# Mixture-of-experts MLP kernel: start-up work (constants, first x loads, casts, first transposes, bias layout) moved out of the hand-synchronised section into scheduler-managed code

A Trainium2 kernel in Tile, reviewed for correctness before it was run.

## The reference

~~~python
import numpy as np
def setup_inputs():
    n_experts, capacity, hidden, expert_hidden = 8, 256, 512, 2048
    return {
        "x": np.random.randn(n_experts, capacity, hidden).astype(np.float32),
        "w1": np.random.randn(n_experts, hidden, expert_hidden).astype(np.float32),
        "w2": np.random.randn(n_experts, expert_hidden, hidden).astype(np.float32),
        "b1": np.random.randn(n_experts, expert_hidden).astype(np.float32),
        "b2": np.random.randn(n_experts, hidden).astype(np.float32),
    }
def reference(x: np.ndarray, w1: np.ndarray, w2: np.ndarray,
              b1: np.ndarray, b2: np.ndarray) -> np.ndarray:
    h = np.matmul(x, w1) + b1[:, np.newaxis, :]
    h = np.maximum(h, 0)
    return (np.matmul(h, w2) + b2[:, np.newaxis, :]).astype(np.float32)
import numpy as _np_drawn
_drawn = setup_inputs
def setup_inputs():
    _np_drawn.random.seed(5911908)
    return _drawn()
~~~

## The kernel before

This version passed the check below.

~~~python
from contextlib import ExitStack
import concourse.bass as bass
import concourse.tile as tile
from concourse import bass_utils, mybir
from concourse._compat import with_exitstack
@with_exitstack
def kernel_body(
    ctx: ExitStack,
    tc: tile.TileContext,
    x: bass.AP,
    w1: bass.AP,
    w2: bass.AP,
    b1: bass.AP,
    b2: bass.AP,
    out: bass.AP,
):
    nc = tc.nc
    fp32 = mybir.dt.float32
    fp16 = mybir.dt.float16
    relu = mybir.ActivationFunctionType.Relu
    PE = mybir.EngineType.PE
    E, T, H = x.shape
    M = w1.shape[2]
    P = 128
    nTB = T // P
    nKC = H // P
    nJ = M // P
    half = nJ // 2
    B = 32
    nB = P // B
    LAG = 3
    NW = 3
    NPH = 4
    GROUPS = {0: 4, 4: 2}
    HALVED = (E - 2, E - 1)
    X_LOADS = {2: 2, 4: 4}
    group_of = {first + i: (first, n) for first, n in GROUPS.items() for i in range(n)}
    def sbuf(name, shape, dtype):
        return ctx.enter_context(nc.sbuf_tensor(name, shape, dtype))
    def sem(name):
        return ctx.enter_context(nc.semaphore(name=name))
    ones1 = sbuf("ones1", [1, P], fp16)
    warm = sbuf("warm", [1, P], fp16)
    b2_sb = sbuf("b2_sb", [1, E * H], fp16)
    b1_rows = sbuf("b1_rows", [E * nB, M // nB], fp32)
    b1T = sbuf("b1T", [P, nJ * B + nB - 1], fp32)
    w1_sb = sbuf("w1_sb", [P, NW * nKC * M], fp16)
    w2_sb = sbuf("w2_sb", [P, NW * nJ * H], fp16)
    xT = sbuf("xT", [P, 2 * nKC * T], fp16)
    hT = sbuf("hT", [P, (LAG + 1) * nJ * T], fp16)
    x32 = [sbuf(f"x32_{e}", [P, nTB, H], fp32) for e in range(2)]
    x16 = {}
    for e in range(2):
        x16[e] = (sbuf(f"x_{e}", [P, nTB, H], fp16), 0, nTB)
    x_group = {}
    for first, n in X_LOADS.items():
        R = n * T // P
        x_group[first] = sbuf(f"x_{first}", [P, R, H], fp16)
        for i in range(n):
            x16[first + i] = (x_group[first], i * (P // n), R)
    results = {}
    for first, n in GROUPS.items():
        t = sbuf(f"out_{first}", [P, n * nTB, H], fp32)
        for i in range(n):
            results[first + i] = t
    results[E - 2], results[E - 1] = x32
    ph = ctx.enter_context(nc.psum_tensor("ph", [P, NPH, H], fp32))
    po = ctx.enter_context(nc.psum_tensor("po", [P, 2 * nTB * H], fp32))
    s_last = sem("last_stores")
    nc.vector.sem_inc(s_last, 16 * len(HALVED))
    section = ctx.enter_context(ExitStack())
    section.enter_context(tc.tile_critical(
        sync_engine=mybir.EngineType.SP, no_gpsimd_drain=True))
    landed = {}
    def load(engine, key, **kw):
        landed[key] = sem(f"d_{key}")
        engine.dma_start(**kw).then_inc(landed[key], 16)
    s_ones = sem("ones")
    s_self = sem("dve_self")
    s_b1 = sem("b1T")
    s_xT = sem("xT")
    s_ph = sem("ph")
    s_credit = sem("ph_free")
    s_po = sem("po")
    s_out = [sem(f"out{tb}") for tb in range(nTB)]
    s_go = sem("weights")
    for e in range(2):
        load(nc.sync, f"x{e}", out=x32[e][:], in_=x[e].rearrange("(p tb) h -> p tb h", tb=nTB))
    def load_x(first):
        n = X_LOADS[first]
        R = n * T // P
        load(nc.gpsimd, f"x{first}", out=x_group[first][:],
             in_=x[first : first + n].rearrange("e (p r) h -> (e p) r h", r=R))
    def load_w1(e):
        if e >= NW:
            nc.gpsimd.wait_ge(s_ph, nJ * (e - NW + 1))
        at = e % NW * nKC * M
        load(nc.gpsimd, f"w1_{e}",
             out=w1_sb[:, at : at + nKC * M].rearrange("p (kc m) -> p kc m", kc=nKC),
             in_=w1[e].rearrange("(p kc) m -> p kc m", kc=nKC))
    def load_w2(e):
        if e >= NW:
            nc.gpsimd.wait_ge(s_po, nTB * (e - NW + 1))
        dst = w2_sb[:, e % NW * nJ * H : (e % NW + 1) * nJ * H].rearrange("p (j h) -> p j h", j=nJ)
        src = w2[e].rearrange("(p j) h -> p j h", j=nJ)
        size = half if e in HALVED else nJ
        for lo in range(0, nJ, size):
            load(nc.gpsimd, f"w2_{e}_{lo}", out=dst[:, lo : lo + size], in_=src[:, lo : lo + size])
    def flush(first):
        n = GROUPS[first]
        for tb in range(nTB):
            nc.gpsimd.wait_ge(s_out[tb], first + n)
        load(nc.gpsimd, f"out{first}", in_=results[first][:],
             out=out[first : first + n].rearrange("e (p r) h -> (e p) r h", r=n * nTB))
    load_w1(0)
    load(nc.gpsimd, "b2", out=b2_sb[:],
         in_=b2.rearrange("e h -> (e h)").rearrange("(o f) -> o f", o=1))
    for s in range(1, E + LAG - 1):
        if s < E:
            if s in X_LOADS:
                load_x(s)
            load_w1(s)
        if s >= LAG:
            load_w2(s - LAG)
    load_w2(E - 1)
    tc.wait_critical_data_deps()
    for first in GROUPS:
        flush(first)
    nc.vector.sem_inc(s_last, -16 * len(HALVED))
    nc.vector.memset(ones1[:], 1.0).then_inc(s_ones, 1)
    nc.scalar.wait_ge(s_ones, 1)
    nc.scalar.activation(out=warm[:], in_=ones1[:], func=relu)
    load(nc.scalar, "b1", out=b1_rows[:], in_=b1.rearrange("e (b i) -> (e b) i", b=nB))
    def transposes(e):
        t, p0, R = x16[e]
        n = R // nTB
        if e >= 2:
            first = max(f for f in X_LOADS if f <= e)
            nc.vector.wait_ge(landed[f"x{first}"], 16)
            nc.vector.wait_ge(s_ph, nJ * (e - 1))
        mine = xT[:, e % 2 * nKC * T : (e % 2 + 1) * nKC * T].rearrange("p (kc t) -> p kc t", kc=nKC)
        last = None
        for g in range(T // R // B):
            src = t[p0 + B * g : p0 + B * (g + 1)]
            for b in range(nB):
                block = src[:, :, b * (H // nB) : (b + 1) * (H // nB)].rearrange(
                    "p (n tb) (i kc) -> p tb kc n i", tb=nTB, kc=nKC)
                dst = mine[b * B : (b + 1) * B].rearrange(
                    "p kc (tb g i n) -> p tb g kc n i", tb=nTB, i=B, n=n)
                if n == 1:
                    last = nc.vector.transpose(out=dst[:, :, g, :, 0, :], in_=block[:, :, :, 0, :])
                    continue
                for tb in range(nTB):
                    last = nc.vector.transpose(out=dst[:, tb, g], in_=block[:, tb])
        last.then_inc(s_xT, 1)
    def evict(e, tb):
        engine = nc.scalar if tb else nc.vector
        copy = nc.scalar.copy if tb else nc.vector.tensor_copy
        first, n = group_of.get(e, (e, 1))
        rows = P // n
        at = (e - first) * rows
        engine.wait_ge(s_po, nTB * e + tb + 1)
        for k in range(n):
            bank = (e % 2 * nTB + tb) * H
            last = copy(out=results[e][at : at + rows, k * nTB + tb, :],
                        in_=po[k * rows : (k + 1) * rows, bank : bank + H])
        last.then_inc(s_out[tb], 1)
    for e in range(2):
        nc.vector.wait_ge(landed[f"x{e}"], 16)
        nc.vector.tensor_copy(out=x16[e][0][:], in_=x32[e][:]).then_inc(s_self, 1)
        nc.vector.wait_ge(s_self, e + 1)
        if e == 0:
            transposes(e)
    nc.vector.wait_ge(landed["b1"], 16)
    for b in range(nB):
        last = nc.vector.transpose(
            out=b1T[b * B : (b + 1) * B, nB - 1 - b : nB - 1 - b + nJ * B],
            in_=b1_rows[:].rearrange("r (i j) -> r j i", j=nJ),
        )
    last.then_inc(s_b1, 1)
    for s in range(E + LAG):
        if s + 1 < E:
            transposes(s + 1)
        if s >= LAG:
            evict(s - LAG, 0)
    nc.scalar.wait_ge(s_b1, 1)
    for s in range(E + LAG):
        if s < E:
            split = group_of.get(s, (s, 1))[1]
            if s > LAG:
                nc.scalar.wait_ge(s_po, nTB * (s - LAG))
            for j in range(nJ):
                at = (s % (LAG + 1) * nJ + j) * T
                bias_at = j * B + s * nB + nB - 1
                nc.scalar.wait_ge(s_ph, nJ * s + j + 1)
                nc.scalar.activation(
                    out=hT[:, at : at + T].rearrange("p (tb k i) -> p tb k i", tb=nTB, k=split),
                    in_=ph[:, j % NPH, 0:T].rearrange("p (tb i k) -> p tb k i", tb=nTB, k=split),
                    func=relu,
                    bias=b1T[:, bias_at : bias_at + 1],
                    scale=1.0,
                ).then_inc(s_credit, 1)
        if s >= LAG:
            evict(s - LAG, 1)
    def go(key, n=1):
        nc.sync.wait_ge(landed[key], 16)
        nc.sync.sem_inc(s_go, n)
    def store(e, p0, p1, engine):
        dst = out[e].rearrange("(p r) h -> p r h", r=nTB)
        engine.dma_start(out=dst[p0:p1], in_=results[e][p0:p1]).then_inc(s_last, 16)
    for s in range(E + LAG):
        if s == 0:
            nc.sync.wait_ge(landed["b2"], 16)
        if s < E:
            nc.sync.wait_ge(s_xT, s + 1)
            go(f"w1_{s}")
        e = s - LAG
        if e >= 2:
            for tb in range(nTB):
                nc.sync.wait_ge(s_out[tb], e - 1)
        if e >= 0 and e not in HALVED:
            go(f"w2_{e}_0", 2)
        elif e == E - 2:
            go(f"w2_{e}_0")
            go(f"w2_{e}_{half}")
        elif e == E - 1:
            go(f"w2_{e}_0")
            for tb in range(nTB):
                nc.sync.wait_ge(s_out[tb], e)
            store(E - 2, 0, P, nc.sync)
            go(f"w2_{e}_{half}")
    for tb in range(nTB):
        nc.sync.wait_ge(s_out[tb], E)
    store(E - 1, 0, P, nc.sync)
    for first in GROUPS:
        nc.sync.wait_ge(landed[f"out{first}"], 16)
    nc.tensor.sem_inc(s_credit, NPH)
    nc.tensor.wait_ge(s_ones, 1)
    def take(s, n=1):
        nc.tensor.wait_ge(s, n).then_inc(s, -n)
    def at(value, most):
        return nc.tensor.snap(value.with_bounds(min_val=0, max_val=most))
    with nc.Fori(0, E + LAG, 1, engines=[PE]) as s:
        nc.tensor.wait_ge(s_credit, NPH)
        w_at = at(s % NW * (nKC * M), (NW - 1) * nKC * M)
        with nc.tensor.If(s < E):
            x_at = at((s & 1) * (nKC * T), nKC * T)
            take(s_go)
            with nc.Fori(w_at, w_at + nJ, half, engines=[PE]) as w_from:
                w_from = w_from.with_bounds(min_val=0, max_val=(NW - 1) * nKC * M + half)
                for j in range(half):
                    for kc in range(nKC):
                        last = nc.tensor.matmul(
                            ph[:, j % NPH, 0:T],
                            w1_sb[:, bass.ds(w_from + (kc * M + j), P, nJ)],
                            xT[:, bass.ds(x_at + kc * T, T)],
                            start=(kc == 0),
                            stop=(kc == nKC - 1),
                        )
                        if kc == 0:
                            last.wait_op(s_credit, j + 1, "sem-ge")
                    last.then_inc(s_ph, 1)
                nc.tensor.sem_inc(s_credit, -half)
        with nc.tensor.If(s >= LAG):
            b_at = at((s - LAG) * H, (E - 1) * H)
            h_at = at(((s + 1) & LAG) * (nJ * T), LAG * nJ * T)
            p_at = at(((s + 1) & 1) * (nTB * H), nTB * H)
            for lo in range(0, nJ, half):
                take(s_go)
                with nc.Fori(h_at, h_at + T, P, engines=[PE]) as h_from:
                    h_from = h_from.with_bounds(min_val=0, max_val=LAG * nJ * T + T - P)
                    o_at = at(p_at + (h_from & P) * (H // P), (2 * nTB - 1) * H)
                    bank = po[:, bass.ds(o_at, H)]
                    if lo == 0:
                        nc.tensor.matmul(bank, ones1[:], b2_sb[:, bass.ds(b_at, H)],
                                         start=True, stop=False)
                    for j in range(lo, lo + half):
                        last = nc.tensor.matmul(
                            bank,
                            hT[:, bass.ds(h_from + j * T, P)],
                            w2_sb[:, bass.ds(w_at + j * H, H)],
                            start=False,
                            stop=(j == nJ - 1),
                        )
                    if lo:
                        last.then_inc(s_po, 1)
    section.close()
    nc.sync.wait_ge(s_last, 16 * len(HALVED))
_INS = ['x', 'w1', 'w2', 'b1', 'b2']
_OUTS = [((8, 256, 512), 'float32')]
def kernel(**inputs):
    import numpy as _np
    import concourse.bacc as _bacc
    import concourse.tile as _tile
    from concourse import mybir as _mybir
    from concourse.bass_utils import run_bass_kernel_spmd as _run
    nc = _bacc.Bacc("TRN2", target_bir_lowering=False, num_devices=1)
    arrays, args = {}, []
    for name in _INS:
        a = _np.ascontiguousarray(inputs[name])
        if a.dtype.kind in "iu":
            a = a.astype(_np.int64)
        arrays[f"in_{name}_dram"] = a
        args.append(nc.dram_tensor(f"in_{name}_dram", a.shape, _mybir.dt.from_np(a.dtype), kind="ExternalInput").ap())
    for i, (shape, dtype) in enumerate(_OUTS):
        dt = _mybir.dt.from_np(_np.dtype(dtype))
        args.append(nc.dram_tensor(f"out_{i}_dram", shape, dt, kind="ExternalOutput").ap())
    with _tile.TileContext(nc) as tc:
        kernel_body(tc, *args)
    r = _run(nc, [arrays], core_ids=[0])
    got = tuple(r.results[0][f"out_{i}_dram"] for i in range(len(_OUTS)))
    return got[0]
~~~

## The change

The start-up of the kernel is taken out of the critical section: the ones vector, the activation warm-up, the b1 and x0/x1 loads, the fp16 casts, the first xT transposes and the b1T layout. The scheduler now derives their semaphores, so `s_ones`, `s_self`, `s_b1` and three DMA semaphores disappear. The weight loads on GpSimd still go out ahead of `tc.wait_critical_data_deps()`. The other engines wait at the section's entry for the finished start-up data and then run the same steady-state pipeline as before.

~~~diff
--- before.py
+++ after.py
@@ -65,28 +65,60 @@
             results[first + i] = t
     results[E - 2], results[E - 1] = x32
     ph = ctx.enter_context(nc.psum_tensor("ph", [P, NPH, H], fp32))
     po = ctx.enter_context(nc.psum_tensor("po", [P, 2 * nTB * H], fp32))
-    s_last = sem("last_stores")
-    nc.vector.sem_inc(s_last, 16 * len(HALVED))
-    section = ctx.enter_context(ExitStack())
-    section.enter_context(tc.tile_critical(
-        sync_engine=mybir.EngineType.SP, no_gpsimd_drain=True))
     landed = {}
     def load(engine, key, **kw):
         landed[key] = sem(f"d_{key}")
         engine.dma_start(**kw).then_inc(landed[key], 16)
-    s_ones = sem("ones")
-    s_self = sem("dve_self")
-    s_b1 = sem("b1T")
     s_xT = sem("xT")
     s_ph = sem("ph")
     s_credit = sem("ph_free")
     s_po = sem("po")
     s_out = [sem(f"out{tb}") for tb in range(nTB)]
     s_go = sem("weights")
+    s_last = sem("last_stores")
+    nc.vector.sem_inc(s_last, 16 * len(HALVED))
+    def transposes(e):
+        t, p0, R = x16[e]
+        n = R // nTB
+        if e >= 2:
+            first = max(f for f in X_LOADS if f <= e)
+            nc.vector.wait_ge(landed[f"x{first}"], 16)
+            nc.vector.wait_ge(s_ph, nJ * (e - 1))
+        mine = xT[:, e % 2 * nKC * T : (e % 2 + 1) * nKC * T].rearrange("p (kc t) -> p kc t", kc=nKC)
+        last = None
+        for g in range(T // R // B):
+            src = t[p0 + B * g : p0 + B * (g + 1)]
+            for b in range(nB):
+                block = src[:, :, b * (H // nB) : (b + 1) * (H // nB)].rearrange(
+                    "p (n tb) (i kc) -> p tb kc n i", tb=nTB, kc=nKC)
+                dst = mine[b * B : (b + 1) * B].rearrange(
+                    "p kc (tb g i n) -> p tb g kc n i", tb=nTB, i=B, n=n)
+                if n == 1:
+                    last = nc.vector.transpose(out=dst[:, :, g, :, 0, :], in_=block[:, :, :, 0, :])
+                    continue
+                for tb in range(nTB):
+                    last = nc.vector.transpose(out=dst[:, tb, g], in_=block[:, tb])
+        return last
+    nc.vector.memset(ones1[:], 1.0)
+    tc.keep_in_program_order(nc.scalar.activation(out=warm[:], in_=ones1[:], func=relu))
+    tc.keep_in_program_order(nc.scalar.dma_start(
+        out=b1_rows[:], in_=b1.rearrange("e (b i) -> (e b) i", b=nB)))
     for e in range(2):
-        load(nc.sync, f"x{e}", out=x32[e][:], in_=x[e].rearrange("(p tb) h -> p tb h", tb=nTB))
+        nc.sync.dma_start(out=x32[e][:], in_=x[e].rearrange("(p tb) h -> p tb h", tb=nTB))
+    for e in range(2):
+        nc.vector.tensor_copy(out=x16[e][0][:], in_=x32[e][:])
+        if e == 0:
+            transposes(e)
+    for b in range(nB):
+        nc.vector.transpose(
+            out=b1T[b * B : (b + 1) * B, nB - 1 - b : nB - 1 - b + nJ * B],
+            in_=b1_rows[:].rearrange("r (i j) -> r j i", j=nJ),
+        )
+    section = ctx.enter_context(ExitStack())
+    section.enter_context(tc.tile_critical(
+        sync_engine=mybir.EngineType.SP, no_gpsimd_drain=True))
     def load_x(first):
         n = X_LOADS[first]
         R = n * T // P
         load(nc.gpsimd, f"x{first}", out=x_group[first][:],
@@ -126,34 +158,9 @@
     tc.wait_critical_data_deps()
     for first in GROUPS:
         flush(first)
     nc.vector.sem_inc(s_last, -16 * len(HALVED))
-    nc.vector.memset(ones1[:], 1.0).then_inc(s_ones, 1)
-    nc.scalar.wait_ge(s_ones, 1)
-    nc.scalar.activation(out=warm[:], in_=ones1[:], func=relu)
-    load(nc.scalar, "b1", out=b1_rows[:], in_=b1.rearrange("e (b i) -> (e b) i", b=nB))
-    def transposes(e):
-        t, p0, R = x16[e]
-        n = R // nTB
-        if e >= 2:
-            first = max(f for f in X_LOADS if f <= e)
-            nc.vector.wait_ge(landed[f"x{first}"], 16)
-            nc.vector.wait_ge(s_ph, nJ * (e - 1))
-        mine = xT[:, e % 2 * nKC * T : (e % 2 + 1) * nKC * T].rearrange("p (kc t) -> p kc t", kc=nKC)
-        last = None
-        for g in range(T // R // B):
-            src = t[p0 + B * g : p0 + B * (g + 1)]
-            for b in range(nB):
-                block = src[:, :, b * (H // nB) : (b + 1) * (H // nB)].rearrange(
-                    "p (n tb) (i kc) -> p tb kc n i", tb=nTB, kc=nKC)
-                dst = mine[b * B : (b + 1) * B].rearrange(
-                    "p kc (tb g i n) -> p tb g kc n i", tb=nTB, i=B, n=n)
-                if n == 1:
-                    last = nc.vector.transpose(out=dst[:, :, g, :, 0, :], in_=block[:, :, :, 0, :])
-                    continue
-                for tb in range(nTB):
-                    last = nc.vector.transpose(out=dst[:, tb, g], in_=block[:, tb])
-        last.then_inc(s_xT, 1)
+    nc.vector.sem_inc(s_xT, 1)
     def evict(e, tb):
         engine = nc.scalar if tb else nc.vector
         copy = nc.scalar.copy if tb else nc.vector.tensor_copy
         first, n = group_of.get(e, (e, 1))
@@ -164,27 +171,13 @@
             bank = (e % 2 * nTB + tb) * H
             last = copy(out=results[e][at : at + rows, k * nTB + tb, :],
                         in_=po[k * rows : (k + 1) * rows, bank : bank + H])
         last.then_inc(s_out[tb], 1)
-    for e in range(2):
-        nc.vector.wait_ge(landed[f"x{e}"], 16)
-        nc.vector.tensor_copy(out=x16[e][0][:], in_=x32[e][:]).then_inc(s_self, 1)
-        nc.vector.wait_ge(s_self, e + 1)
-        if e == 0:
-            transposes(e)
-    nc.vector.wait_ge(landed["b1"], 16)
-    for b in range(nB):
-        last = nc.vector.transpose(
-            out=b1T[b * B : (b + 1) * B, nB - 1 - b : nB - 1 - b + nJ * B],
-            in_=b1_rows[:].rearrange("r (i j) -> r j i", j=nJ),
-        )
-    last.then_inc(s_b1, 1)
     for s in range(E + LAG):
         if s + 1 < E:
-            transposes(s + 1)
+            transposes(s + 1).then_inc(s_xT, 1)
         if s >= LAG:
             evict(s - LAG, 0)
-    nc.scalar.wait_ge(s_b1, 1)
     for s in range(E + LAG):
         if s < E:
             split = group_of.get(s, (s, 1))[1]
             if s > LAG:
@@ -234,9 +227,8 @@
     store(E - 1, 0, P, nc.sync)
     for first in GROUPS:
         nc.sync.wait_ge(landed[f"out{first}"], 16)
     nc.tensor.sem_inc(s_credit, NPH)
-    nc.tensor.wait_ge(s_ones, 1)
     def take(s, n=1):
         nc.tensor.wait_ge(s, n).then_inc(s, -n)
     def at(value, most):
         return nc.tensor.snap(value.with_bounds(min_val=0, max_val=most))
~~~

## The check

The check is the build for the chip, then a run in the instruction-level simulator with its race detector on. The run must end, and the outputs must be finite and agree with the reference within bounds. The ways it can end:

A. it passes
B. a data race: two accesses to the same memory (SBUF, PSUM or DRAM) that nothing orders, a PSUM bank conflict among them
C. a semaphore race: a wait that different increments can meet, or an increment or clear that is not ordered with a wait and can change what the wait sees
D. deadlock or hang: instructions wait on each other for ever, whether the build finds the cycle, the simulator stops, or the run times out
E. NaN or inf turns up in an output or on the way
F. wrong values: finite, but they differ from the reference by more than the check allows
G. a read of memory that was never written or still holds another tile's data, or an access out of bounds
H. the build refuses the kernel: no space, an operand or instruction that the hardware rules do not allow, or a check of the builder such as low-precision accumulation
I. the chip stops the program with an error

## The review, before the run

**What replaces the deleted waits.** Five buffers now cross from scheduled code into the section:
- `ones1`: DVE writes, PE reads.
- `xT` slot 0: DVE writes, PE reads.
- `x_1`: DVE writes and reads.
- `b1T`: DVE writes, ACT reads.
- `x32`: loaded by DMA and read by the casts, later overwritten by `evict` for experts 6 and 7.

What orders them is the wait at the section's entry; `tc.wait_critical_data_deps()` moves only GpSimd's wait to a later point. The entry wait stands before the first section instruction of DVE, ACT, SP and PE, so every consumer lies behind it.

**The bare increment.** `nc.vector.sem_inc(s_xT, 1)` replaces an increment attached to the last transpose. The Trainium skill's page "PSUM — Partial Sum Buffer" says a sequencer-only increment does not signal completion of earlier engine work. Alone it would let PE read `xT` early. It comes after the dependency wait, which must already cover the transposes because the section reads `xT`. The chain DVE `s_xT` → SP `s_go` → PE `s_ph` → ACT then also carries `ones1` and `b1T`.

**DVE after DVE.** `transposes(1)` reads `x_1`, cast by DVE in the start-up, and the wait on `s_self` is gone. The Trainium skill's page "VectorE: DVE Perf Modes" says the drain does not make this safe. The section entry must therefore wait on DVE's own tick. The scheduler handles the same hazard in the start-up, between the cast of `x_0` and `transposes(0)`.

**GpSimd before the wait.** Those loads write only `w1_sb`, `w2_sb`, `b2_sb` and `x_group`, none of which the start-up touches. Pool blocks in `load_w1(3)` on `s_ph >= 16` before reaching the dependency point. That is harmless unless the point is an all-engine rendezvous. The earlier version had the same order and ran.

**Counts.**
- `s_xT`: one bare increment plus seven from `transposes(s + 1).then_inc(s_xT, 1)` makes 8. SP waits for 1 to 8. The bare increment precedes the others in DVE order, so no other increment can meet the first wait.
- `s_go`: 8 for w1 and 16 for w2 make 24. PE takes 8 + 16.
- `s_last`: +32, −32, then two stores of 16. The −32 precedes `s_xT` on DVE and so precedes the stores.
- `s_credit`, `s_ph`, `s_po`, `s_out`: code unchanged.

**Least trusted place.** `nc.sync.wait_ge(s_last, 16 * len(HALVED))` stands after the section and names no buffer. The early +32 already satisfies it. The section now has to wait for the start-up, so SP may sit idle with this wait ready. If the scheduler lifted it ahead of the section, the last stores would go unawaited and the −32 could be unordered with the wait. It is safe if bare semaphore instructions keep program order around the section. The old version already relied on that for the same pair, though its section was ready at once.

**Buffers reused.** `x32[0]` and `x32[1]` become results for experts 6 and 7. Their casts finish long before `evict(6, ...)`, through `s_po`. `xT` slot 0 is rewritten by `transposes(2)` only after `s_ph >= 16`, and slot 1 is untouched by the start-up.

**Uninitialised reads.** Bias columns run from 3 to 511. The four transposes cover columns 0–511, 1–512, 2–513 and 3–514 on their partition groups, so every column read is written. `warm` is never read.

**Python names.** No use of `landed["x0"]`, `landed["x1"]`, `landed["b1"]`, `s_ones`, `s_self` or `s_b1` remains. `transposes` returns `last`, and its waits run only for `e >= 2`, after `load_x` has filled `landed`.

**Scalar queue.** Both ACT instructions are wrapped in `tc.keep_in_program_order`, which fixes warm-up before the b1 load. Either order is correct.

**Numerics, PSUM, layouts.** Operands, dtypes, banks and start flags are unchanged. The instructions only move.

Chances: A 62%, B 10%, C 8%, D 8%, E 1%, F 2%, G 2%, H 6%, I 1%.

Forecast: A.

## The result

The version failed with a semaphore race.

~~~text
SemaphoreRace: The program ends on core 0 but no engine of the core is ordered after these semaphore increments. Wait for each on core 0 before the program ends (a plain Pool drain also waits for Pool's own DMAs):
  semaphore $107 last_stores: SP (I-594) (incremented it to 16), SP (I-599) (incremented it to 32)
~~~

## The repair

A later version passed the same check. Against the failing version:

~~~diff
--- before.py
+++ after.py
@@ -277,6 +277,7 @@
                     if lo:
                         last.then_inc(s_po, 1)
     section.close()
+    tc.no_sync_barrier()
     nc.sync.wait_ge(s_last, 16 * len(HALVED))
 _INS = ['x', 'w1', 'w2', 'b1', 'b2']
 _OUTS = [((8, 256, 512), 'float32')]
~~~

## Why

**The fault.** Four steps make up the `s_last` protocol, with `len(HALVED)` equal to 2:
- `nc.vector.sem_inc(s_last, 16 * len(HALVED))` before the section raises the semaphore from 0 to 32.
- `nc.vector.sem_inc(s_last, -16 * len(HALVED))` inside the section takes it back to 0.
- `store(E - 2, 0, P, nc.sync)` and `store(E - 1, 0, P, nc.sync)` each add 16 on completion, giving 16 and then 32.
- `nc.sync.wait_ge(s_last, 16 * len(HALVED))` after `section.close()` waits for 32.

The wait asks for the same number that the opening credit already supplies. It covers the stores only if it executes after the −32. Executed earlier, it passes on the credit and says nothing about the stores.

**What the message shows.** It names two SP increments, "incremented it to 16" and "incremented it to 32". Those values fit the two stores counting up from 0 after the −32. It also says that no engine is ordered after either of them. A wait for 32 standing on SP behind both stores would be ordered after both, because nothing else could then bring the count to 32. So the wait written last in the source did not act last.

The reading that fits is that the scheduler placed the wait ahead of the section. The wait reads and writes no buffer and sits outside the critical section. Nothing in the failing code ties it to the section's end.

**Why this change exposed it.** These `s_last` operations are the same in both versions. Before the change, the only instruction traced ahead of the section was the opening `sem_inc`, so the section had no earlier buffer work to wait for. The change put the x0, x1 and b1 loads, the casts and the first transposes into scheduled code ahead of it. The section now depends on them: `x32`, for one, is loaded outside the section and overwritten inside it. On this reading, while that work is pending, SP has a wait that is ready and a section that is not.

The credit also decides the form of the failure. Without it, a wait standing ahead of the section on SP, before SP's own stores, could not be met there (not run).

**The repair.** The one added line, `tc.no_sync_barrier()`, stands between `section.close()` and the final wait. All increments, thresholds and engines are unchanged, and the version passes. By its name and position it fixes scheduling order, so that the wait follows the section on SP.

With that order the protocol is sound. The −32 precedes `nc.vector.sem_inc(s_xT, 1)` on DVE, and SP waits on `s_xT` before it issues the stores. At the final wait the count is therefore 0 plus the stores' increments, and 32 means that both have landed. This cures the fault, because the existing wait now covers the stores. No other line was touched, so the rest of the start-up move had no part in the repair.

**Not settled.** The scheduled instruction order is not printed, so the lifted wait is inferred from the message and from the one-line repair. Nothing printed here defines `no_sync_barrier`. The message does not say whether the early wait was also unordered with the −32, nor exactly how far ahead the wait was placed.

## On a chip

It could do harm: by the tool's message no engine is ordered after the stores of experts 6 and 7, so the program could end before they have landed and the tail of the output could be missing or stale when read, although work at the kernel's end might hide this by timing. This rests on the code, the tool's message and the Trainium skill's page "DMA: Bandwidth & Descriptors", which says that only the full completion increment shows that the data has landed; no chip run is shown.

## The review in hindsight

The review found the fault and then forecast A. Under "Least trusted place" it wrote that the wait "names no buffer", that "The early +32 already satisfies it", and that if the scheduler lifted it, "the last stores would go unawaited". That is the tool's message in advance, yet C received 8%.

The step that went wrong is "It is safe if bare semaphore instructions keep program order around the section. The old version already relied on that for the same pair, though its section was ready at once." The condition was left unproved, and the earlier pass was counted as support although the same sentence names the difference that voids it.

The code offered evidence against the condition. The change wraps two ACT instructions in `tc.keep_in_program_order`, which would be needless if program order were the default for scheduled code, and the final wait has no such wrapper. No line ties that wait to the section, so the suspicion was still open when the forecast was made.

The counts for `s_xT` and the reasoning on the start-up buffers were not contradicted by the result.

## What to carry to other kernels

When work is moved from a hand-synchronised section into scheduled code ahead of it, check every bare semaphore wait left outside the section: with no buffer operand, no data dependency keeps it in place, so look for the line that does. Be most careful where an earlier credit already meets the wait's threshold, since a misplaced wait is then met without the work that it should cover. An earlier pass does not prove the ordering once the change alters when the section becomes ready.
